# A change to a kernel

A Trainium2 kernel in raw Bass. Each change is traced through the code before it is run; then its result is given, and at the end why.

## The inputs

From the reference program:

~~~python
D_MODEL = 1024
BATCH = 1
SEQ = 1024
DEPTH = 2
N_MIXERS = 2
N_LRU_LAYERS = (DEPTH + N_MIXERS - 1) // N_MIXERS
N_RWKV_LAYERS = DEPTH // N_MIXERS
D_RNN = 1280
LRU_BLOCKS = 10
LRU_BLOCK = D_RNN // LRU_BLOCKS
CONV_WIDTH = 4
LRU_C = 8.0
LRU_MIN_RAD = 0.9
LRU_MAX_RAD = 0.999
RW_HEAD = 64
RW_HEADS = D_MODEL // RW_HEAD
LORA_DECAY = 64
LORA_AAA = 64
LORA_MV = 32
LORA_GATE = 160
N_SHIFT_MIX = 6
RW_GN_EPS = 64e-5
D_FF = ((8 * D_MODEL // 3 + 255) // 256) * 256
D_PLE = 256
RMS_EPS = 1e-6
_first_inputs = first_inputs
_narrow_inputs = first_inputs
DEPTH_2 = 1
CONV_WIDTH_2 = D_MODEL
CONV_SIZE = 31
SSM_WIDTH = D_MODEL // 2
SSM_GROUP = 16
SSM_GROUPS = SSM_WIDTH // SSM_GROUP
SSM_STATE = 64
DT_MIN = 0.001
DT_MAX = 0.1
LN_EPS = 1e-5
IN_SPLITS = (2 * CONV_WIDTH_2, CONV_WIDTH_2, SSM_WIDTH, SSM_WIDTH, D_MODEL, D_MODEL)
IN_WIDTH = sum(IN_SPLITS)
IN_OFFSETS = [int(v) for v in np.cumsum(IN_SPLITS)[:-1]]
_drawn_inputs = setup_inputs
def setup_inputs(seed=0):
    out = dict(first_inputs(seed))
    for name, value in second_inputs(seed + 1).items():
        if name != "x":
            out[name + "_2"] = value
    return out
def setup_inputs(seed=0):
    import zlib
    import numpy as np
    out = dict(_drawn_inputs(seed))
    spreads = {}
    factors = {'conv_b_2': 5.302,
     'conv_ln_gain_2': 3.648,
     'conv_ln_bias_2': 8.0,
     'ssm_lambda_re_2': 64.0,
     'ssm_lambda_im_2': 40.872,
     'ssm_log_dt_2': 44.208,
     'ssm_b_re_2': 57.296,
     'ssm_b_im_2': 58.672,
     'ssm_c_re_2': 58.928,
     'ssm_c_im_2': 56.64,
     'b_ssm_glu_2': 61.1,
     'post_norm_gain_2': 3.592}
    for name, (base, spread) in spreads.items():
        noise = np.random.default_rng([zlib.crc32(name.encode()), seed]).standard_normal(out[name].shape)
        drawn = base * np.exp(spread * noise) if base else spread * noise
        out[name] = jnp.asarray(drawn.astype(out[name].dtype))
    for name, factor in factors.items():
        out[name] = (out[name] * factor).astype(out[name].dtype)
    return out
~~~

## The kernel

This version passes the check below. Parts that the changes do not touch are left out, as marked.

~~~python
import numpy as np
import concourse.bass as bass
from concourse import mybir
from contextlib import ExitStack
P = 128
T = 1024
HALF = 512
D = 1024
DT = D // P
RNN = 1280
RT = RNN // P
FF = 2816
# ... lines 13 to 21 left out
CHUNK = 64
# ... lines 23 to 50 left out
    def passed(self, n):
        self.base += n
# ... lines 53 to 59 left out
def build(nc, A, out, stop=None, start=None):
# ... lines 61 to 64 left out
    with ctx:
# ... lines 66 to 119 left out
        pc = sb("rw_pc", [P, DT, T // CHUNK])
# ... lines 121 to 126 left out
        def after(name, n):
            s = sig(name)
            return s.sem, s.at(n)
        def tick(name, by=1):
            return sig(name).sem, by
        def passed(counts):
            for name, n in counts.items():
                sig(name).passed(n)
# ... lines 135 to 145 left out
        class Flow:
# ... lines 147 to 193 left out
            def hi(self, act, upto):
                while self.next_hi <= min(upto, len(self.strips) - 1):
# ... lines 196 to 201 left out
                    act.activation(self.slot(whi, n), self.raw[n], ACT.Copy).then_inc(*tick("w_hi"))
# ... lines 203 to 213 left out
            def half(self, turn, h):
                return ps[self.bank_of[turn]][:, h, :]
# ... lines 216 to 250 left out
            def passed(self):
                n, j = len(self.strips), len(self.loads)
                passed({"w_in_0": 16 * ((j + 1) // 2), "w_in_1": 16 * (j // 2), "w_hi": n, "w_lo": n, "w_mm": n})
                passed({f"ps_out_{a}": n for a, n in enumerate(self.uses)})
# ... lines 255 to 312 left out
        class Fast:
# ... lines 314 to 318 left out
            def quad(self, first, second, half, order=range(7)):
# ... lines 320 to 324 left out
                self.units.append({i: W.unit(self.block(self.SLOT[i], half).rearrange("p e (k n) -> p e k n", n=P), half, came[i])
                                   for i in order})
# ... lines 327 to 384 left out
            def copy_x(self, act, q, free):
# ... lines 386 to 388 left out
                act.activation(self.e[:, :, :].rearrange("p e n -> p (e n)"), self.W.flat(self.turns[q][0]), ACT.Copy)\
                   .then_inc(*tick("q_x"))
            def copy_p(self, act, q, free):
# ... lines 392 to 394 left out
                act.activation(self.s[:, :, :].rearrange("p e n -> p (e n)"), self.W.flat(self.turns[q][2]), ACT.Copy)\
                   .then_inc(*tick("q_p"))
            def copy_u(self, act, q, free):
                act.wait_ge(*after("w_mm", self.units[q][3] + 1))
                act.wait_ge(*free)
                act.activation(self.e[:, :, :].rearrange("p e n -> p (e n)"), self.W.flat(self.turns[q][0]), ACT.Copy)\
# ... lines 401 to 403 left out
            def passed(self):
                n = len(self.units)
                passed({f"q_in_{k}": 16 * n for k in range(4)})
                passed({"q_sum": 4 * n, "q_x": n, "q_p": n, "q_u": n, "q_c22": 2 * n, "q_7a": n})
        class FastOperand:
# ... lines 409 to 427 left out
            def high(self, act, i, j):
                act.wait_ge(*{0: after("n_raw", j + 1), 1: after("n_raw", 2 * j + 5), 4: after("n_raw", 2 * j + 6),
                              2: after("n_t", j + 1), 3: after("n_t", 2 * j + 6)}[i])
                act.activation(self.hx[i][:, j, :], self.lr[i][:, j, :], ACT.Copy).then_inc(*tick("n_hi"))
            def high_whole(self, act, i):
                act.wait_ge(*after("n_t", 16 if i == 6 else 20))
                act.activation(self.hx[i][:, :, :], self.lr[i][:, :, :], ACT.Copy).then_inc(*tick("n_hi"))
# ... lines 435 to 497 left out
            def passed(self):
                passed({"n_sq": DT, "n_sum": DT - 1, "n_raw": 12, "n_t": 20, "n_hi": 22, "n_lo": 12, "n_late": 4,
                        "n_norm": 1, "n_rms": 1})
        class LateOperand(FastOperand):
# ... lines 502 to 507 left out
            def high(self, act, i, j):
                act.wait_ge(*{0: after("n_raw", j + 1), 1: after("n_raw", j + 5), 2: after("n_t", j + 1)}[i])
                act.activation(self.hx[i][:, j, :], self.lr[i][:, j, :], ACT.Copy).then_inc(*tick("n_hi"))
            def high_whole(self, act, i):
                act.wait_ge(*(after("n_raw", 12) if i == 4 else after("n_t", {5: 8, 3: 12, 6: 16}[i])))
                act.activation(self.hx[i][:, :, :], self.lr[i][:, :, :], ACT.Copy).then_inc(*tick("n_hi"))
# ... lines 514 to 544 left out
            def passed(self):
                passed({"n_sq": DT, "n_sum": DT - 1, "n_raw": 12, "n_t": 16, "n_hi": 16, "n_lo": 12, "n_late": 4,
                        "n_norm": 1, "n_rms": 1})
        HX = dram("ffn_x", [len(FAST_GROUPS), 7, P, 4, HALF])
        class FastFeed:
            FIRST = (0, 2, 1, 3, 4, 5, 6)
            def __init__(self, W, l, fast, X, Z, lr, room):
                self.W, self.l, self.fast, self.X, self.Z, self.lr = W, l, fast, X, Z, lr
                self.p, self.ph, self.pl_, self.gate, self.up, self.g = room
                w_in, w_out = A[f"ffn_in{l}"], A[f"ffn_out{l}"]
# ... lines 555 to 567 left out
                for at, half in FAST_GROUPS:
                    for h in range(2):
                        cols = slice(at * P, (at + 2 * half) * P)
                        fast.quad(w_out[4 * h:4 * h + 2, :, cols], w_out[4 * h + 2:4 * h + 4, :, cols], half)
# ... lines 572 to 585 left out
            def emit(self, block, tail, ahead=3):
# ... lines 587 to 652 left out
                def _(act):
# ... lines 654 to 665 left out
                    def high(v, i):
                        act.wait_ge(*after(f"x7_in_{i}", 16 * v))
                        act.activation(part(hx, v, i), part(lr, v, i), ACT.Copy).then_inc(*tick("x7_hi"))
# ... lines 669 to 725 left out
                    act.activation(ph, p, ACT.Copy).then_inc(*tick("p_hi"))
# ... lines 727 to 874 left out
            def passed(self):
                n, out = self.inner, self.count - self.inner
                passed({"p_in": 16, "p_hi": 1, "p_lo": 1, "gate_act": DT, "ple_done": DT, "q_g": 2 * n, "q_silu": 2 * n,
                        "q_v": n, "q_h": 2 * n, "q_t": 4 * n, "hx_g": 32 * n, "hx_e": 16 * n, "hx_s": 16 * n,
                        "q_c11": out, "q_efree": out, "q_sfree": out, "x7_hi": 21, "x7_lo": 21})
                passed({f"x7_in_{i}": 48 for i in range(7)})
# ... lines 881 to 916 left out
            def passed(self):
                passed({"tail_sq": DT, "tail_sum": DT - 1, "tail_mean": 1, "tail_r": 1})
        R_ = dram("rwd_r", [DT, P, T])
        PAIRS = T // (2 * CHUNK)
        QD = dram("rw_arbkv", [PAIRS, P, DT, 5, 2 * CHUNK])
        def by_pair(m, j):
            return QD[:, :, m, j, :].rearrange("c p t -> p c t")
        def in_pairs(x):
            return x.rearrange("p (c t) -> p c t", t=2 * CHUNK)
# ... lines 926 to 933 left out
        class SsmPrepare:
# ... lines 935 to 963 left out
            def back(self, sp):
# ... lines 965 to 987 left out
            def step(self, act):
                act.wait_ge(*after("sp_in", 48))
                act.activation(self.v["dt"][:, :], self.lam[:, 2, :], ACT.Exp).then_inc(*tick("sp_dt"))
# ... lines 991 to 996 left out
            def states_out_of(self, act, c):
# ... lines 998 to 1001 left out
                act.activation(self.two[:, :, :].rearrange("p z n -> p (z n)"), W.flat(turn), ACT.Copy).then_inc(*W.out(turn))
# ... lines 1003 to 1020 left out
            def on_vector(self, dve):
# ... lines 1022 to 1024 left out
                V = {n: t[:, :] for n, t in v.items()}
# ... lines 1026 to 1168 left out
            def passed(self):
                passed({"sp_in": 48, "sp_dt": 1, "sp_angle": 1, "sp_mag": 1, "sp_sin": 2, "sp_chain": self.chain.n, "sp_rot": 1})
                passed({n: SU for n in ("sp_va", "sp_bt_mm", "sp_cq", "sp_gd_mm", "sp_gd")})
                passed({n: 16 * SU for n in ("sp_bt_out", "sp_cq_out", "sp_rot_out", "sp_gd_out")})
                passed({"h_kept": 16 * DT})
# ... lines 1174 to 1180 left out
        class ScanRoom:
            def __init__(self, at):
                self.G = at("sc_G", [P, 4, 2, DT, P], fp32, 32)
                self.Z = at("sc_Z", [P, 2, DT, HEAD], fp32, 64)
                self.ops = at("sc_ops", [P, DT, 5, 2 * CHUNK], fp32, 72)
                self.rt = at("sc_rt", [P, DT, 2 * CHUNK], fp32, 92)
                self.mask = at("sc_mask", [P, 2, CHUNK], fp32, 96)
                self.level = at("sc_level", [P, 5, CHUNK], fp32, 184.75)
                self.first = at("sc_first", [P, CHUNK], fp32, 96.5)
                self.eye = at("sc_eye", [P, CHUNK], fp32, 97)
                self.UV = at("sc_UV", [P, 4, 2, DT, HEAD], fp32, 97.25)
                self.XX = at("sc_XX", [P, 4, DT, CHUNK], fp32, 113.25)
                self.XT = at("sc_XT", [P, 3, 2, DT, CHUNK], fp32, 121.25)
                self.NT = at("sc_NT", [P, 5, DT, CHUNK], fp32, 133.25)
                self.Wt = [at(f"sc_Wt{l}", [P, DT, CHUNK], fp32, k) for l, k in enumerate((144.25, 146.25, 150.25, 68, 70))]
                self.grown = at("sc_grown", [P, DT, HEAD], fp32, 148.25)
                self.BK = at("sc_BK", [P, 4, 2, DT, HEAD], fp32, 152.25)
                self.at = at("sc_at", [P, DT, 2 * CHUNK], fp32, 172.25)
                self.S = at("sc_S", [P, 2, DT, HEAD], fp32, 176.25)
                early, late = at("sc_Gx", [P, 2, DT, CHUNK], fp32, 180.25), at("sc_Gy", [P, 2, DT, CHUNK], fp32, 168.25)
                self.Gx = [early[:, 0, :, :], early[:, 1, :, :], late[:, 0, :, :], late[:, 1, :, :]]
        class TimeMixIn:
# ... lines 1203 to 1324 left out
            def emit(self, block, last_read):
# ... lines 1326 to 1330 left out
                L = {n: (lambda z, x=x: x[:, z, :]) for n, x in self.late.items()}
                heads = const[:, 2, :]
                root = stage[2]
                def by_chunk(x):
                    return x.rearrange("p (c t) -> p c t", t=CHUNK)
# ... lines 1336 to 1357 left out
                def _(sp):
# ... lines 1359 to 1376 left out
                    def store(m):
# ... lines 1378 to 1380 left out
                        for i, (name, j) in enumerate((("ks", 0), ("aa", 2), ("rr", 1), ("ab", 3))):
                            sp.wait_ge(*after("op_q", 4 * m + i + 1))
                            if m == DT - 2:
                                sp.dma_start(scan.ops[:, m, j, :], L[name](z)[:, 0:2 * CHUNK])\
# ... lines 1385 to 1390 left out
                    def store_first_pair(m):
                        for i, (name, j) in enumerate((("ks", 0), ("aa", 2), ("rr", 1), ("ab", 3))):
                            sp.wait_ge(*after("op_q", 4 * m + i + 1))
                            src = r_tile(m) if name == "rr" else L[name](m % 2)
                            sp.dma_start(scan.ops[:, m, j, :], src[:, 0:2 * CHUNK]).then_inc(*tick("scan_in_b", 16))
# ... lines 1396 to 1412 left out
                    prepare.back(sp)
# ... lines 1414 to 1486 left out
                def _(act):
                    def x_high(z, k, src):
                        act.wait_ge(*x_free(z, k))
                        act.activation(xh[:, k, :], src, ACT.Copy).then_inc(*tick("tm_hi"))
# ... lines 1491 to 1509 left out
                    def hidden(j):
# ... lines 1511 to 1517 left out
                        act.activation(hid[j][0], p, ACT.Copy).then_inc(*tick("lora_hi"))
                    def put(key, turn, dst):
# ... lines 1520 to 1523 left out
                        act.activation(stage[j % 3], W.flat(turn), ACT.Copy).then_inc(*W.out(turn))
                        act.wait_ge(*W.freed(turn))
                        act.dma_start(dst, in_pairs(stage[j % 3])).then_inc(*tick(f"tm_out_{j % 3}", 16))
                    def put_gate(j):
# ... lines 1528 to 1531 left out
                        act.activation(gates_kept[j], W.flat(turn), ACT.Copy).then_inc(*W.out(turn))
                    def key_out(m):
# ... lines 1534 to 1541 left out
                        act.activation(L["ks"](z), W.flat(turn), ACT.Copy).then_inc(*W.out(turn))
# ... lines 1543 to 1559 left out
                    def powers(m):
# ... lines 1561 to 1568 left out
                        act.activation(pex[:, z, :, 1:1 + CHUNK], by_chunk(L["ss"](z)), ACT.Exp, scale=-DECAY).then_inc(*tick("op_p"))
                        act.wait_ge(*after("op_p", m + 1))
                        act.activation(L["ss"](z), L["ss"](z), ACT.Exp, scale=DECAY).then_inc(*tick("op_pi"))
                        act.activation(pc[:, m, :], pex[:, z, :, CHUNK], ACT.Copy).then_inc(*tick("op_pc"))
# ... lines 1573 to 1582 left out
                    prepare.step(act)
# ... lines 1584 to 1640 left out
                def _(dve):
# ... lines 1642 to 1702 left out
                    def finish_keys(m):
# ... lines 1704 to 1711 left out
                        dve.scalar_tensor_tensor(out=by_chunk(ks), in0=by_chunk(kk), scalar=-1.0, in1=pex[:, z, :, 0:CHUNK],
                                                 op0=ALU.mult, op1=ALU.mult).then_inc(*tick("op_q"))
                    def finish_rest(m):
# ... lines 1715 to 1721 left out
                        dve.tensor_tensor(by_chunk(rr), by_chunk(rr), pex[:, z, :, 1:1 + CHUNK], ALU.mult).then_inc(*tick("op_q"))
# ... lines 1723 to 1756 left out
                    dve.memset(reset[:, 0:T:CHUNK], 0.0).then_inc(*tick("op_consts"))
# ... lines 1758 to 1779 left out
            def passed(self):
                n = len(self.stored)
                passed({f"tm_out_{s}": 16 * ((n - s + 2) // 3) for s in range(3)})
                passed({"tm_x": DT, "tm_hi": 4 * DT, "tm_lo": 4 * DT, "mx_t": 3 * DT, "mx_x": 3 * DT, "x_free": 3 * (DT - 1),
                        "lora_act": 3, "lora_pre": 3, "lora_hi": 3, "lora_lo": 3, "w_scaled": 6, "tm_lead": 1, "op_consts": 3, "mu1": 2,
                        "op_q": 4 * DT, "g_mm": 6, "g_low": 2})
                passed({n: DT for n in ("sa_mm", "op_sq", "op_ab", "op_s", "op_p", "op_pi", "op_pc", "op_k2", "op_rk", "op_n2", "op_rksum",
                                        "op_log", "op_root", "op_kk", "op_b")})
                passed({f"op_{n}_in_{z}": 16 * DT // 2 for n in "rv" for z in range(2)})
                passed({f"op_out_{n}_{z}": 16 * DT // 2 for n in ("rr", "ks", "aa", "ab", "vv") for z in range(2)})
                passed({"op_out_rr_0": 16})
        @stage
        def first_layer():
            PART = (5, 5)
            with ExitStack() as c:
# ... lines 1795 to 1834 left out
                pex = at("op_p", [P, 2, T // CHUNK, 1 + CHUNK], fp32, 136)
# ... lines 1836 to 1843 left out
                Z = Operand(W, 1, "norm_ple0", zh, zl, rms[:, 0, :], up[:, :], gate[:, :], rms[:, 1, :])
# ... lines 1845 to 1874 left out
                with nc.Block() as block:
# ... lines 1876 to 1939 left out
                    def _(act):
# ... lines 1941 to 1953 left out
                        def y_high(n):
# ... lines 1955 to 1957 left out
                            act.activation(ys[n][0], raw_y[n], ACT.Copy).then_inc(*tick("y_hi"))
# ... lines 1959 to 2152 left out
                        dve.wait_ge(*after("w_mm", at_out[1][-1] + 1))
                    retire({f"h_in_{k}": 16 for k in range(DT)})
                    retire({n: RT for n in ("lru_mm", "lru_av", "lru_tz", "lru_e", "lru_ee", "lru_s", "lru_x", "lru_b", "lru_h", "y_done", "y_hi", "y_lo",
                                            "gelu", "rec_lead")})
                    retire({"par_in": 16, "gain_in": 16, "const_in": 16, "gw_in_0": 16 * RT, "gw_in_1": 16 * RT, "prep": chain_n.pop(), "prep_exp": 1,
                            "prep_log": 1, "eps": 1, "conv": 4 * RT})
                    F.emit(block, tail, 0)
                    M.emit(block, F.at_gate[-1])
                F.passed()
                fast.passed()
                Y.passed()
                M.passed()
                prepare.passed()
                tail.passed()
                W.passed()
                operands_passed(2)
        @stage
        def rwkv_scan(QD, pc, o, room):
            NC = T // CHUNK
            PAIRS = NC // 2
            LEVELS = 5
            RING = 4
            NTS = 5
            TURNS = 3
            smask, slevel, sfirst, seye, ops, rt, at = room.mask, room.level, room.first, room.eye, room.ops, room.rt, room.at
            G, BK, UV, XX, XT, Gx, NT, Wt, Z, S, grown = (room.G, room.BK, room.UV, room.XX, room.XT, room.Gx, room.NT, room.Wt, room.Z,
                                                           room.S, room.grown)
            bank = [ps[b // 2][:, b % 2, :] for b in range(8)]
            eight = [b.rearrange("p (m t) -> p m t", m=DT) for b in bank]
            four = [b.rearrange("p (m t) -> p m t", m=4) for b in bank]
            paired = [b.rearrange("p (e g t) -> p e g t", e=2, g=4) for b in bank]
# ... lines 2184 to 2189 stand in the diff
                return t.unsqueeze(1).to_broadcast([P, DT, CHUNK])
            def part(t, l, b):
                return t.rearrange("p m (g b c) -> p (m g) b c", b=2, c=2 << l)[:, :, b, :]
            def part_of_tile(t, l, b):
                return t.rearrange("p (g b c) -> p g b c", b=2, c=2 << l)[:, :, b, :]
            def part_of_two(t, l):
                return t.rearrange("p e (g b c) -> p e g b c", b=2, c=2 << l)[:, :, :, 0, :]
            def chunk(n):
                return 0 <= n < NC
            def step(n, j):
                c, l = n - STEPS[j][0], STEPS[j][1]
                return (c, l) if chunk(c) else None
            def before(n, j):
                return step(n, j - 1) if j > 0 else step(n - 1, 4)
            PERIODS = range(NC + 3)
            order, turned_order = {}, {}
            for n in PERIODS:
                for j in range(5):
                    if step(n, j) is not None:
                        order[step(n, j)] = len(order)
                        if STEPS[j][1] < LEVELS - 1:
                            turned_order[step(n, j)] = len(turned_order)
            def turned_in(n, j):
                if n % 2 == 0 and chunk(n):
                    return {2: (n // 2, "B"), 4: (n // 2, "V")}.get(j)
                if n % 2 == 1 and chunk(n + 1):
                    return {4: (n // 2 + 1, "K")}.get(j)
            turn, incs = {}, []
            def claim(key, by=1):
                turn[key] = len(incs)
                incs.append(by)
            def claim_score(n):
                for h in range(2):
                    for e in range(2):
                        claim(("score", n, h, e))
# ... lines 2225 to 2229 left out
            for n in PERIODS:
                if chunk(n - 3) and n - 3 < NC - 1:
                    claim(("S", n - 3))
                if chunk(n + 1):
                    claim_score(n + 1)
                if chunk(n - 2):
# ... lines 2236 to 2238 left out
                if chunk(n - 2):
# ... lines 2240 to 2253 left out
            def gone(key):
                t = turn[key]
                return after(f"ring_{t % RING}", used(t) + incs[t])
            with nc.Block() as block:
                @block.sync
                def _(sp):
# ... lines 2260 to 2262 left out
                    def load_a(p):
                        if p >= 1:
                            sp.wait_ge(*after("pe_Z", 2 * p))
                        sp.dma_start(at[:, :, :], QD[p, :, :, AT, :]).then_inc(*tick("at_in", 16))
                    def load_r(p):
                        if p >= 1:
                            sp.wait_ge(*after("pe_ys", 2 * p))
                        sp.dma_start(rt[:, :, :], QD[p, :, :, RTS, :]).then_inc(*tick("rt_in", 16))
# ... lines 2271 to 2275 left out
                    for p in range(PAIRS):
                        if p + 1 < PAIRS:
                            load(p + 1, AT, 2, "ops_in_ar", after("pe_score", 4 * p + 4))
                            load(p + 1, BT, 2, "ops_in_bk", after("pe_time", 3 * p + 2))
                            load(p + 1, VT, 1, "ops_in_v", after("pe_time", 3 * p + 3))
# ... lines 2281 to 2284 left out
                def _(pe):
                    def score(n):
                        x = ops[:, :, :, (n % 2) * CHUNK:(n % 2 + 1) * CHUNK]
                        for h in range(2):
# ... lines 2289 to 2295 left out
                            for e in range(2):
                                enter(pe, ("score", n, h, e))
                            for m in range(4 * h, 4 * h + 4):
                                for z, src in enumerate((BT, KT)):
                                    for e in range(2):
                                        r = half(1 - e if z == 0 else e)
                                        mm = pe.matmul(four[place(("score", n, h, e))][r, m - 4 * h, :].rearrange("p (j t) -> p j t", j=2),
                                                       x[half(e), m, src, :], x[half(e), m, AT:RTS + 1, :],
                                                       start=True, stop=True)
                            mm.then_inc(*tick("pe_score"))
                    def in_time(p, name):
# ... lines 2307 to 2315 left out
                        mm.then_inc(*tick("pe_time"))
                    def grow(w):
                        cw, lw = w
                        iw = order[w]
                        if lw == 0:
                            pe.wait_ge(*after("sc_turned", 2 * cw + 2))
                        else:
                            pe.wait_ge(*after("sc_XT", 2 * turned_order[cw, lw - 1] + 2))
                        pe.wait_ge(*after("sc_NT", iw + 1))
# ... lines 2325 to 2328 left out
                    def spread(x):
                        cx, lx = x
                        ix = order[x]
# ... lines 2332 to 2334 left out
                        for m in range(DT):
                            for e in range(2):
                                mx = pe.matmul(part_of_tile(eight[2 + ix % 2][half(e), m, :], lx, 1), Wt[lx][half(e), m, :],
                                               part_of_tile(XX[half(e), cx % 4, m, :], lx, 1), start=True, stop=True)
# ... lines 2339 to 2344 left out
                    def zed(n):
                        a = n % 2
                        pe.wait_ge(*gone(("score", n, 1, 1)))
                        pe.wait_ge(*gone(("time", n // 2, "V", 1)))
                        pe.wait_ge(*after("at_in", 16 * (n // 2 + 1)))
                        pe.wait_ge(*after("sc_S", n + 1))
                        enter(pe, ("Z", n))
                        for m in range(DT):
                            for e in range(2):
                                pe.matmul(eight[place(("Z", n))][half(e), m, :], G[half(e), n % 4, e, m, 0:CHUNK], UV[half(e), n % 4, e, m, :],
                                          start=True, stop=False)
                            for e in range(2):
                                mm = pe.matmul(eight[place(("Z", n))][half(e), m, :], at[half(e), m, a * CHUNK:(a + 1) * CHUNK], S[half(e), a, m, :],
                                               start=False, stop=True)
                        mm.then_inc(*tick("pe_Z"))
                    def u_step(n):
                        pe.wait_ge(*after("sc_XX", order[n, LEVELS - 1] + 1))
                        pe.wait_ge(*gone(("Z", n)))
                        enter(pe, ("U", n))
                        for m in range(DT):
                            for e in range(2):
                                mm = pe.matmul(eight[place(("U", n))][half(1 - e), m, :], XX[half(e), n % 4, m, :], Z[half(e), n % 2, m, :],
                                               start=True, stop=True)
                        mm.then_inc(*tick("pe_U"))
                    def state(n):
                        pe.wait_ge(*gone(("U", n)))
                        pe.wait_ge(*gone(("time", n // 2, "B", 1)))
# ... lines 2372 to 2377 left out
                    def out_of_state(n):
                        a = n % 2
                        enter(pe, ("y", n))
                        pe.wait_ge(*after("rt_in", 16 * (n // 2 + 1)))
                        pe.wait_ge(*after("sc_S", n + 1))
                        for m in range(DT):
                            for e in range(2):
                                mm = pe.matmul(eight[place(("y", n))][half(e), m, :], S[half(e), a, m, :], rt[half(e), m, a * CHUNK:(a + 1) * CHUNK],
                                               start=(m == 0), stop=False, skip_group_check=True)
                        mm.then_inc(*tick("pe_ys"))
                    def out_of_scores(n):
                        pe.wait_ge(*gone(("U", n)))
                        for m in range(DT):
                            for e in range(2):
                                mm = pe.matmul(eight[place(("y", n))][half(e), m, :], UV[:, n % 4, e, m, :],
                                               G[:, n % 4, e, m, CHUNK:2 * CHUNK], start=False, stop=(m == DT - 1), skip_group_check=True)
                        mm.then_inc(*tick("pe_y"))
                    score(0)
                    in_time(0, "K")
                    for n in PERIODS:
                        inverse(step(n, 0), before(n, 0))
                        if chunk(n - 3):
                            if n - 3 < NC - 1:
                                state(n - 3)
                            out_of_scores(n - 3)
                        inverse(step(n, 1), before(n, 1))
                        if chunk(n + 1):
                            score(n + 1)
                        inverse(step(n, 2), before(n, 2))
                        if chunk(n - 2):
                            zed(n - 2)
                        if turned_in(n, 2):
                            in_time(*turned_in(n, 2))
                        inverse(step(n, 3), before(n, 3))
                        if chunk(n - 2):
                            out_of_state(n - 2)
                        inverse(step(n, 4), before(n, 4))
                        if chunk(n - 2):
                            u_step(n - 2)
                        if turned_in(n, 4):
                            in_time(*turned_in(n, 4))
                @block.scalar
                def _(act):
                    def w_out(w):
                        if w is None:
                            return
                        c, l = w
                        i = order[w]
                        act.wait_ge(*after("pe_W", i + 1))
                        if c == 0:
                            act.wait_ge(*after("sc_zero", l + 1))
                        for q in range(2):
# ... lines 2430 to 2442 stand in the diff
                            act.wait_ge(*after("sc_NT", order[n - 4, LEVELS - 1] + 1))
                        for e in range(2):
                            act.activation(Gx[n % 4][half(1 - e), :, :], G[half(1 - e), n % 4, e, :, 0:CHUNK], ACT.Copy).then_inc(*tick("sc_raw"))
                    def time_out(p, name, e, a):
                        dst = UV if name == "V" else BK
                        act.wait_ge(*after("pe_time", 3 * p + 1 + ("K", "B", "V").index(name)))
                        if p >= 2:
                            act.wait_ge(*(after("pe_y", 2 * p - 2) if name == "V" else after("pe_S", 2 * p - 3 + a)))
                        act.activation(dst[half(1 - e if name == "B" else e), (2 * p + a) % 4, e, :, :],
                                       eight[place(("time", p, name, e))][half(a), :, :], ACT.Copy).then_inc(*out(("time", p, name, e)))
                    def z_out(n):
                        act.wait_ge(*after("pe_Z", n + 1))
                        if n == 0:
                            act.wait_ge(*after("op_out_ab_0", 0))
                        act.activation(Z[:, n % 2, :, :], eight[place(("Z", n))], ACT.Copy).then_inc(*out(("Z", n)))
                    def u_out(n):
                        act.wait_ge(*after("pe_U", n + 1))
                        act.activation(UV[half(1), n % 4, 0, :, :], eight[place(("U", n))][half(1), :, :], ACT.Copy)\
                           .then_inc(*out(("U", n)))
# ... lines 2462 to 2468 stand in the diff
                    for n in PERIODS:
                        p, even = n // 2, n % 2 == 0
                        w_out(step(n, 0))
                        if turned_in(n - 1, 4):
                            for e in range(2 if even else 1):
                                for a in ((1,) if even else (0, 1)):
                                    time_out(*turned_in(n - 1, 4), e, a)
                        if chunk(n - 3):
                            y_out(n - 3)
                        if not even and turned_in(n - 1, 4):
                            for a in range(2):
# ... lines 2480 to 2487 stand in the diff
                        if chunk(n + 1):
                            to_gx(n + 1)
# ... lines 2490 to 2499 stand in the diff
                            for e in range(2):
                                time_out(*turned_in(n, 4), e, 0)
                @block.gpsimd
                def _(pl):
                    def zero(l):
                        pl.wait_ge(*after(("op_out_ks_0", "op_out_ks_0", "op_out_ks_1", "op_out_ab_1", "op_out_ab_1")[l], 0))
# ... lines 2506 to 2521 stand in the diff
                          .then_inc(*tick("sc_NT"))
                    zero(0)
                    zero(1)
                    pl.wait_ge(*after("sc_const", 64))
                    begin(0)
                    for n in PERIODS:
                        for j in range(5):
                            level(step(n, j))
                            if n == 0 and j == 0:
                                for l in range(2, LEVELS):
                                    zero(l)
                        if chunk(n + 1):
                            begin(n + 1)
                @block.vector
                def _(dve):
                    def score_out(n):
                        if n == 3:
                            dve.wait_ge(*after("op_out_rr_1", 0))
                            dve.wait_ge(*after("op_out_vv_1", 0))
                        for h in range(2):
                            dve.wait_ge(*after("pe_score", 2 * n + h + 1))
                            if n >= 4 and h == 0:
                                dve.wait_ge(*after("pe_y", n - 3))
                            for e in range(2):
                                dve.tensor_tensor(G[:, n % 4, e, 4 * h:4 * h + 4, :], four[place(("score", n, h, e))],
                                                  smask[:, :, :].rearrange("p a t -> p (a t)").unsqueeze(1).to_broadcast([P, 4, P]),
                                                  ALU.mult).then_inc(*out(("score", n, h, e)))
                    def turn_over(n, name):
                        for e in range(2):
                            dve.transpose(XT[half(1 - e), n % TURNS, e, :, :].rearrange("p m t -> p (m t)"),
                                          XX[half(e), n % 4, :, :].rearrange("p m t -> p (m t)")).then_inc(*tick(name))
                    def turned(n):
                        dve.wait_ge(*after("sc_eye_added", n + 1))
                        if n >= TURNS:
                            dve.wait_ge(*after("pe_W", order[n - TURNS, LEVELS - 1] + 1))
                        turn_over(n, "sc_turned")
                    def x_out(x):
# ... lines 2559 to 2561 left out
                        k = order[x]
                        dve.wait_ge(*after("pe_XX", k + 1))
                        if l > 0:
                            dve.wait_ge(*after("sc_XX", order[n, l - 1] + 1))
                        mine = part(XX[:, n % 4, :, :], l, 1)
                        dve.tensor_tensor(mine, part(eight[2 + k % 2], l, 1), mine, ALU.add).then_inc(*tick("sc_XX"))
                        if l < LEVELS - 1:
                            dve.wait_ge(*after("sc_XX", k + 1))
                            turn_over(n, "sc_XT")
                    def u_out(n):
                        dve.wait_ge(*after("pe_U", n + 1))
                        dve.tensor_copy(UV[half(0), n % 4, 1, :, :], eight[place(("U", n))][half(0), :, :]).then_inc(*out(("U", n)))
                    def state_out(n):
                        a = n % 2
                        dve.wait_ge(*after("pe_S", n + 1))
                        dve.wait_ge(*after("sc_S", n + 1))
                        dve.tensor_tensor(grown[:, :, :], eight[place(("S", n))], S[:, a, :, :], ALU.add).then_inc(*out(("S", n)))
                        dve.wait_ge(*gone(("S", n)))
                        dve.tensor_tensor(S[:, 1 - a, :, :], grown[:, :, :], pc[:, :, n:n + 1].to_broadcast([P, DT, HEAD]), ALU.mult)\
                           .then_inc(*tick("sc_S"))
                    dve.memset(S[:, 0, :, :], 0.0).then_inc(*tick("sc_S"))
                    dve.memset(XT[:, :, :, :, :], 0.0).then_inc(*tick("sc_clear"))
                    dve.wait_ge(*after("sc_clear", 1))
                    dve.wait_ge(*after("sc_const", 64))
                    score_out(0)
                    turned(0)
                    for n in PERIODS:
                        x_out(before(n, 0))
                        if chunk(n - 3) and n - 3 < NC - 1:
                            state_out(n - 3)
                        x_out(before(n, 1))
                        if chunk(n + 1):
                            score_out(n + 1)
                        x_out(before(n, 2))
                        x_out(before(n, 3))
                        if chunk(n + 1):
                            turned(n + 1)
                        x_out(before(n, 4))
# ... lines 2600 to 2612 stand in the diff
                self.W, self.o, self.hi, self.lo, self.bn, self.rs, self.sq = W, o, hi, lo, bn, rs, sq
                self.xs = [(hi[:, k, :], lo[:, k, :]) for k in range(DT)]
                self.vars = [W.extra(k % 2) for k in range(4)]
                self.sums = [W.extra(2 + k % 2) for k in range(DT)]
                self.vars += [W.extra(2 + k % 2) for k in range(4, DT)]
                self.at = [W.strip(A["rw_o"][m, :, :], DT) for m in range(2)]
                self.at += [W.strip(A["rw_o"][m, :, :], DT) for m in range(2, DT)]
            def emit(self, block, Y, fast):
                W, o, at = self.W, self.o, self.at
                heads = const[:, 2, :]
                @block.sync
                def _(sp):
                    def load(k):
                        if k >= 3:
                            sp.wait_ge(*after("ro_b", k - 2))
                        sp.dma_start(self.bn[:, k % 3, :], BN[k, :, :]).then_inc(*tick(f"ro_bn_in_{k % 3}", 16))
                    def back(k):
                        sp.wait_ge(*after("ro_gated", k + 1))
                        m = GATE_AT[k]
                        sp.dma_start(H[:, m, :], HS_[m, :, :]).then_inc(*tick("h_back_a" if k < 6 else "h_back_b", 16))
                    W.load(sp, at[0])
                    load(0)
                    W.load(sp, at[1])
                    for k in range(1, DT):
                        load(k)
                        if k == 2:
                            W.load(sp, at[3])
                        if k >= 4:
                            back(k - 4)
                    for k in range(4, DT):
                        back(k)
# ... lines 2644 to 2679 left out
                def _(act):
# ... lines 2681 to 2695 left out
                    def high(k):
                        act.wait_ge(*after("ro_gated", k + 1))
                        act.activation(self.hi[:, k, :], o[:, k, :], ACT.Copy).then_inc(*tick("ro_hi"))
# ... lines 2699 to 2783 left out
            def passed(self):
                passed({n: DT for n in ("ro_sum", "ro_sq", "ro_var", "ro_root", "ro_n", "ro_b", "ro_gated", "ro_hi", "ro_lo")})
                passed({f"ro_bn_in_{k}": 16 * ((DT - k + 2) // 3) for k in range(3)})
                passed({"h_back_a": 16 * 6, "h_back_b": 16 * 2})
# ... lines 2788 to 2836 left out
            def passed(self):
                passed({"tail_sq": 2 * DT, "tail_sum": 2 * DT - 2, "tail_mean": 2, "tail_r": 2, "tail_g2": 2, "tail_weight": 1})
        ZC, GC, GS, XD = (dram(f"hyd_{n}", [DT, P, T]) for n in ("zc", "gc", "gs", "x"))
        U_, ZS = (dram(f"hyd_{n}", [SU, P, T]) for n in ("u", "zs"))
        class HybridIn:
            LEAD = TAPS - 1
            AT_ONCE = 7
            def __init__(self, W, xh, xl, tail, room):
# ... lines 2845 to 2848 left out
                self.order = []
                for k in range(DT):
                    self.order += [("cb", k), ("ca", k)]
                    cut = 3 if k < DT - 1 else len(others)
                    self.order += others[:cut]
# ... lines 2854 to 2856 left out
                for j, (kind, i) in enumerate(self.order):
                    self.at.append(W.strip(A["hybrid_in"][row[kind] + i, :, :], DT))
                    if j == len(self.order) - 4:
                        self.mean_turn = W.extra()
                    if j == len(self.order) - 2:
                        self.var_turn = W.extra()
                self.number = {key: n for key, n in zip(self.order, self.at)}
                self.stored = [key for key in self.order if key[0] not in ("ca", "cb")]
            def emit(self, block, last_read):
                W, order, at, number = self.W, self.order, self.at, self.number
# ... lines 2867 to 2872 left out
                func = {"zc": ACT.Silu, "u": ACT.Copy, "zs": ACT.Silu, "gc": ACT.Sigmoid, "gs": ACT.Sigmoid}
# ... lines 2874 to 2926 left out
                def _(act):
# ... lines 2928 to 2935 left out
                    for m in range(DT):
                        act.wait_ge(*after("x12", m + 1))
                        act.activation(xh[:, m, :], tmp[m % 2], ACT.Copy).then_inc(*tick("x12_hi"))
                    tail.scalar_root(act, 1)
                    for key, n in zip(order, at):
# ... lines 2941 to 2969 left out
                def _(dve):
# ... lines 2971 to 3029 left out
                    for key, n in zip(order, at):
# ... lines 3031 to 3064 left out
            def passed(self):
                passed({"x12": DT, "x12_hi": DT, "x12_lo": DT, "x_done": DT, "gain": 1, "cu_lead": 1,
                        "taps": (TAPS + 1) * DT, "ln_total": DT - 1, "ln_mean": 1, "ln_c": DT - 1, "ln_sq": DT,
                        "ln_squares": DT - 1, "ln_var": 1, "ln_root": 1, "ln_n": 4})
                passed({"sr_in": 16 * SU, "sb_in": 16 * SU, "su_in": 16 * SU})
                passed({f"x_out_{m}": 16 for m in range(DT)})
                passed({f"hy_out_{s}": 4 * len(self.stored) for s in range(4)})
        @stage
        def second_layer():
            with ExitStack() as c:
# ... lines 3075 to 3108 left out
                Z = Operand(W, 0, "norm_ple1", zh, zl, rms[:, 0, :], up[:, :], gate[:, :], rms[:, 1, :])
# ... lines 3110 to 3131 left out
        def hybrid():
            with ExitStack() as c:
# ... lines 3134 to 3157 left out
                with nc.Block() as block:
# ... lines 3159 to 3237 left out
                    def _(act):
# ... lines 3239 to 3246 left out
                        def y_high(m):
                            act.wait_ge(*after("glu_z", m + 1))
                            act.wait_ge(*after("w_mm", at_glu[-1] + 1))
                            act.activation(yh[:, m, :], y[:, m, :], ACT.Copy).then_inc(*tick("y_hi"))
                        def c_high(k):
                            act.wait_ge(*after("ln_y", k + 1))
                            act.activation(ch[:, k, :], H[:, k, :], ACT.Copy).then_inc(*tick("c_hi"))
# ... lines 3254 to 3270 left out
                        for m in range(DT):
                            W.hi(act, at_so[m] + 2)
                            act.wait_ge(*after("co_added", m + 1))
                            act.activation(mh[:, m, :], H[:, m, :], ACT.Copy).then_inc(*tick("m_hi"))
# ... lines 3275 to 3373 left out
        class SsmTail:
# ... lines 3375 to 3383 left out
            def high(self, act, m, y):
                act.wait_ge(*after("sy_t", m + 1))
                act.activation(self.yh[:, m, :], y[:, m, :], ACT.Copy).then_inc(*tick("y_hi"))
# ... lines 3387 to 3392 left out
        def ssm(block, at, early, y, tail):
# ... lines 3394 to 3420 left out
            def _(pe):
# ... lines 3422 to 3465 left out
                def back(k):
# ... lines 3467 to 3492 left out
                back(0)
                carried(1)
                within(2)
                back(1)
                carried(2)
                within(3)
                back(2)
                carried(3)
                back(3)
            @block.scalar
            def _(act):
                def turned(k):
                    act.wait_ge(*after("pe_ut", k + 1))
                    act.activation(ut[:, 8 * k:8 * k + 8, :].rearrange("p g c -> p (g c)"), flat[1], ACT.Copy).then_inc(*tick("su_t"))
                def states(k):
# ... lines 3508 to 3510 left out
                    act.activation(b[:, k % 2, :, :, :].rearrange("p z q c -> p (z q c)"), flat[2], ACT.Copy).then_inc(*tick("sb_b"))
                def chunks(k):
# ... lines 3513 to 3515 left out
                    act.activation(uc[:, k % 2, :, :, :].rearrange("p g j h -> p j g h"),
                                   flat[0].rearrange("p (j g h) -> p j g h", j=SC, g=8), ACT.Copy).then_inc(*tick("su_c"))
                def outputs(k):
# ... lines 3519 to 3521 left out
                    for e in range(2):
                        act.activation(yc[:, k, :, e:8:2, :].rearrange("p i q h -> p q i h"),
                                       ps[3 - k % 2][:, e, :].rearrange("p (q i h) -> p q i h", q=4, i=SC), ACT.Copy)\
# ... lines 3525 to 3611 left out
def scan_constants():
    i, t = np.meshgrid(np.arange(P) % CHUNK, np.arange(CHUNK), indexing="ij")
    def step(i, t, s):
        return (i // (2 * s) == t // (2 * s)) & (i % (2 * s) < s) & (t % (2 * s) >= s)
    return {"scan_mask": np.stack([i < t, i <= t], 1).astype(np.float32),
            "scan_level": np.stack([step(i, t, s) for s in (2, 4, 8, 16, 32)], 1).astype(np.float32),
            "scan_first": step(i, t, 1).astype(np.float32)}
# ... lines 3619 to 3661 left out
def kernel(**inputs):
# ... lines 3663 to 3666 left out
    for name, a in laid_out(inputs).items():
# ... lines 3668 to 3673 left out
~~~

## The check

Each version is built for the chip and then run in the instruction-level simulator with its race detector on. The run must end, and the outputs must be finite and agree with the reference within bounds. A version can fail by a data race, a semaphore race, a deadlock, NaN or inf, wrong values, a read of memory that it has not written, or a refusal by the build. The simulator fills memory that was never written with NaN and refuses most reads of bytes that still belong to an earlier tile.

## Change 1, to the kernel above

~~~diff
--- before.py
+++ after.py
@@ -2184,6 +2184,7 @@
             AT, RTS, BT, KT, VT = range(5)
             TURNED = {"B": BT, "K": KT, "V": VT}
             STEPS = ((0, 0), (1, 2), (2, 4), (0, 1), (1, 3))
+            LAG = {l: back for back, l in STEPS}
             def half(e):
                 return slice(e * HEAD, (e + 1) * HEAD)
             def by_m(t):
@@ -2430,13 +2431,8 @@
                             for e in range(2):
                                 act.activation(part_of_two(Wt[l][half(e), q:DT:2, :], l), part_of_two(paired[i % 2][half(q), e, :, :], l),
                                                ACT.Copy).then_inc(*tick("sc_W"))
-                    def to_xx(n):
+                    def to_gx(n):
                         act.wait_ge(*gone(("score", n, 1, 1)))
-                        if n >= 4:
-                            act.wait_ge(*after("pe_U", n - 3))
-                        for e in range(2):
-                            act.activation(XX[half(e), n % 4, :, :], G[half(1 - e), n % 4, e, :, 0:CHUNK], ACT.Copy).then_inc(*tick("sc_raw"))
-                    def to_gx(n):
                         if n == 2:
                             act.wait_ge(*after("op_out_aa_0", 0))
                         if n >= 4:
@@ -2462,7 +2458,6 @@
                     def y_out(n):
                         act.wait_ge(*after("pe_y", n + 1))
                         act.activation(o[:, :, n * CHUNK:(n + 1) * CHUNK], eight[place(("y", n))], ACT.Copy).then_inc(*out(("y", n)))
-                    to_xx(0)
                     to_gx(0)
                     for e in range(2):
                         time_out(0, "K", e, 0)
@@ -2480,8 +2475,6 @@
                                 time_out(*turned_in(n - 1, 4), 1, a)
                         w_out(step(n, 1))
                         w_out(step(n, 2))
-                        if chunk(n + 1):
-                            to_xx(n + 1)
                         if chunk(n - 2):
                             z_out(n - 2)
                         w_out(step(n, 3))
@@ -2490,10 +2483,10 @@
                         if turned_in(n, 2):
                             for a in range(2):
                                 time_out(*turned_in(n, 2), 0, a)
-                        w_out(step(n, 4))
                         if turned_in(n, 2):
                             for a in range(2):
                                 time_out(*turned_in(n, 2), 1, a)
+                        w_out(step(n, 4))
                         if chunk(n - 2):
                             u_out(n - 2)
                         if not even and turned_in(n, 4):
@@ -2506,16 +2499,26 @@
                         pl.memset(Wt[l][:, :, :], 0.0).then_inc(*tick("sc_zero"))
                     def begin(n):
                         x = XX[:, n % 4, :, :]
-                        pl.wait_ge(*after("sc_raw", 4 * n + 2))
-                        pl.tensor_tensor(x, x, by_m(sfirst[:, :]), ALU.mult).then_inc(*tick("sc_first"))
-                        pl.wait_ge(*after("sc_first", n + 1))
+                        pl.wait_ge(*gone(("score", n, 1, 1)))
+                        if n >= 4:
+                            pl.wait_ge(*after("pe_U", n - 3))
+                        if n == 0:
+                            pl.wait_ge(*after("sc_zero", 2))
+                        else:
+                            pl.wait_ge(*after("sc_NT", max(i for (c, l), i in order.items() if c + LAG[l] < n) + 1))
+                        for e in range(2):
+                            if e == 1:
+                                pl.wait_ge(*after("sc_first", 2 * n + 1))
+                            pl.tensor_tensor(XX[half(e), n % 4, :, :], G[half(1 - e), n % 4, e, :, 0:CHUNK], by_m(sfirst[:, :])[half(1 - e), :, :],
+                                             ALU.mult).then_inc(*tick("sc_first"))
+                        pl.wait_ge(*after("sc_first", 2 * n + 2))
                         pl.tensor_tensor(x, x, by_m(seye[:, :]), ALU.add).then_inc(*tick("sc_eye_added"))
                     def level(w):
                         if w is None:
                             return
                         n, l = w
                         i = order[w]
-                        pl.wait_ge(*after("sc_raw", 4 * n + 4))
+                        pl.wait_ge(*after("sc_raw", 2 * n + 2))
                         if i >= NTS:
                             pl.wait_ge(*after("pe_W", i - NTS + 1))
                         pl.tensor_tensor(NT[:, i % NTS, :, :], Gx[n % 4], by_m(slevel[:, l, :]), ALU.mult)\
@@ -2600,13 +2603,13 @@
                         if chunk(n - 2):
                             u_out(n - 2)
             passed({"sc_const": 64, "scan_in_a": 16, "scan_in_b": 144})
-            passed({"at_in": 16 * PAIRS, "rt_in": 16 * PAIRS, "pe_score": 2 * NC, "pe_time": 3 * PAIRS, "sc_raw": 4 * NC, "sc_turned": 2 * NC,
+            passed({"at_in": 16 * PAIRS, "rt_in": 16 * PAIRS, "pe_score": 2 * NC, "pe_time": 3 * PAIRS, "sc_raw": 2 * NC, "sc_first": 2 * NC, "sc_turned": 2 * NC,
                     "sc_XT": 2 * len(turned_order), "sc_zero": LEVELS})
             passed({n: 16 * (PAIRS - 1) for n in ("ops_in_ar", "ops_in_bk", "ops_in_v")})
             passed({f"ring_{b}": sum(incs[b::RING]) for b in range(RING)})
             passed({n: len(order) for n in ("pe_W", "pe_XX", "sc_NT", "sc_XX")})
             passed({"sc_W": 4 * len(order), "sc_clear": 1})
-            passed({n: NC for n in ("sc_first", "sc_eye_added", "pe_Z", "pe_U", "pe_ys", "pe_y", "sc_S")})
+            passed({n: NC for n in ("sc_eye_added", "pe_Z", "pe_U", "pe_ys", "pe_y", "sc_S")})
             passed({"pe_S": NC - 1})
         class TimeMixOut:
             def __init__(self, W, o, hi, lo, bn, rs, sq):
~~~

### Trace

1. The diff, hunk by hunk.
 - `LAG` is added: level to periods back.
 - Scalar: `to_xx` goes (its waits were ring and `pe_U`, its ticks `sc_raw`). `to_gx` now opens with `gone(("score", n, 1, 1))`.
 - Scalar: the calls `to_xx(0)` and `to_xx(n + 1)` go.
 - Scalar: `w_out(step(n, 4))` moves behind both `time_out` loops of `turned_in(n, 2)`.
 - Pool: `begin` waits on the ring, `pe_U`, `sc_zero` or `sc_NT`, then writes XX from G in two halves, each ticking `sc_first`. `level` waits for `sc_raw` 2n+2.
 - `passed`: `sc_raw` 2·NC, `sc_first` 2·NC.

2. Counts. `to_gx` ticks `sc_raw` once per e, so chunk n ends at 2n+2, which is what `level` waits for. With NC = 16 the total is 32 = 2·NC. `sc_first`: chunk 0 reaches 1 then 2, waits 2n+1 = 1 and 2n+2 = 2; chunk 7 reaches 15 and 16; chunk 15 reaches 31 and 32 = 2·NC. All these ticks come from Pool, and e=1 waits for e=0, so no tick can stand in for another. `sc_eye_added` keeps one per chunk.

3. `LAG` and the `sc_NT` wait. `LAG` is {0:0, 2:1, 4:2, 1:0, 3:1}. For n=1, entries with c + LAG < 1 are (0,0) order 0 and (0,1) order 1, so the wait is 2. Period 0 issues exactly those two. For n=2, period 1 adds (1,0), (0,2), (1,1), (0,3): orders 2 to 5, wait 6. `begin(n)` is issued at the end of period n-1, after all five `level` calls, and `order` counts by period, so the value is always the number already issued by Pool itself. For n=0 the wait is `sc_zero` 2 after `zero(0)`, `zero(1)`. None can hang on a later Pool instruction.

4. Are the G bytes written before Pool reads them? DVE's `score_out(n)` writes G[n%4] in the order h0e0, h0e1, h1e0, h1e1. The last one increments the ring semaphore awaited by `gone(("score", n, 1, 1))`. The Trainium skill says VectorE's queue is strict FIFO, and the completion of the last write stands behind the others. Columns 0:CHUNK of all eight m are covered by h=0 and h=1. The Scalar read in `to_gx` gets the same wait in its own right, replacing the one lost with `to_xx`.

5. Can DVE overwrite G while Pool reads it? `score_out(n+4)` waits for `pe_y` n+1. Before that DVE itself ran `turned(n)`, waiting for `sc_eye_added` n+1. The eye addition waits for `sc_first` 2n+2, so both G reads have finished. For n=0 this is `score_out(4)` in period 3, long after `turned(0)`. Scalar's `to_gx(n)` read is covered by `sc_raw`, then `sc_NT`, PE's `grow`, and the chain to U and `pe_y`. Closed.

6. XX reuse. `begin(4)` writes slot 0, last held by chunk 0. It waits for `pe_U` 1, thus `u_step(0)`, which itself waited for `sc_XX` of (0,4). The DVE transposes of chunk 0 precede that last `x_out` on DVE. `begin(15)` waits for `pe_U` 12, chunk 11, same slot 3. The guard equals the removed one, now on the engine that writes.

7. First writes of XX after the previous stage. XX spans 113.25 to 121.25 KiB. Does `begin(3)` lose a store wait that Scalar held? The old Scalar reached `to_xx(3)` after `to_gx(2)`, which waits for `op_out_aa_0`. Pool in period 2 runs `level((2,0))`, waiting for `sc_raw` 6, hence `to_gx(2)` and its wait; the ring wait for score 3 also follows DVE's waits for `op_out_rr_1` and `op_out_vv_1`. Slots 0 to 2 were formerly written before that `aa_0` wait, and the ring wait now precedes them equally. No store guard is dropped.

8. Operands on Pool. in0 is G on half(1-e), [64, 8, 64]; in1 is the broadcast mask sliced to the same half; out is XX on half(e), [64, 8, 64]. All are SBUF, fp32, starts 0 or 64, partition step in dim 0. Input and output halves differ. Does this involve another core's partitions? The Trainium skill's GPSIMD page warns that consecutive Pool instructions are no barrier between the cores, so an instruction reading what a different core wrote needs a semaphore. Here G comes from DVE behind the ring wait; e=1 waits for e=0; the eye addition waits for both. Earlier Pool writes are finished by the `sc_NT` or `sc_zero` wait. A refusal of shifted output halves is not stated in the skill; this remains the least supported point.

9. Mask values. `sfirst` depends on partition modulo CHUNK (`np.arange(P) % CHUNK`), so half(1-e) carries the same values as half(e). The old code copied G from half(1-e) to half(e), then multiplied by the mask of half(e). The product is identical. `sc_const` 64 is awaited before `begin(0)`.

10. Other waits lost with `to_xx`: Scalar's `pe_U`. `z_out(n-2)` rewrites Z[n%2], last read by `u_step(n-4)`. In period n-1 Scalar's `u_out(n-3)` waited for `pe_U` n-2, past the needed n-3. For n=4: `u_out(1)` in period 3 waited for 2; the need is 1. `to_gx` writes Gx behind its own `sc_NT` wait of order[n-4, 4]+1, and only Pool's `level` reads Gx.

11. The moved `w_out(step(n, 4))`. In even period n, PE issues `in_time(n/2, "B")` before `inverse(step(n, 3), …)`, so `pe_time` does not depend on the moved evacuation. For p=2, n=4: a=1 needs `pe_S` 2, from `state(1)` earlier in the same PE period. BK slots have their own guards. `w_out` uses the banks of `paired[i % 2]` and ticks `sc_W`, not the ring, so ring increments keep their order. For n=4, PE's ring entries for V wait on ring turns that the B time evacuations free, now sooner.

12. Deadlock through `begin(n+1)`? It needs score n+1 evacuated (DVE, before `turned(n+1)` in period n) and `pe_U` n-2 (period n-1 on PE). DVE's `turned(n+1)` needs `begin(n+1)`, which needs Pool's `level(step(n, 4))`, whose `pe_W` refers five orders back, to period n-1. For n=4, it refers to step(3,4). No link leads back to DVE work after `turned(5)`. The tail, n = 16 to 18, has no `begin`. No cycle.

13. Weighing: counts, reuse, order and progress all close. The riskiest new access is Pool's read of G into the opposite half of XX; `gone(("score", n, 1, 1))` closes the producer side, and `sc_first` 2n+2 closes the in-place addition. The remaining doubt is unseen rules for half-shifted Pool operands. The forecast is that it passes.

Verdict before the run: it passes the check (chance of passing: 85 in 100).

### Result

The version passed the check. It also gave the right result on a Trainium2 chip.

## Why change 1 passed

A near version failed with a data race:

~~~text
RaceCondition: Serialization hazard (Pool instruction with Q7 core 4 writing SBUF partitions 64-79 then Pool instruction with Q7 core 0 writing SBUF partitions 64-79): the earlier instruction is Pool instruction #242 and engine Pool is only synchronized with Pool instructions through #240 when the current instruction issues; two Q7 cores both reading, or both writing, the same 16 SBUF partitions at the same time can corrupt data and hang the Pool engine (seen on trn2 hardware). Make the Pool engine wait for the earlier instruction's completion before it issues the current one.
Earlier instruction:
[cut]
~~~

From that version to this one:

~~~diff
--- before.py
+++ after.py
@@ -2185,4 +2185,5 @@
             TURNED = {"B": BT, "K": KT, "V": VT}
             STEPS = ((0, 0), (1, 2), (2, 4), (0, 1), (1, 3))
+            LAG = {l: back for back, l in STEPS}
             def half(e):
                 return slice(e * HEAD, (e + 1) * HEAD)
@@ -2502,5 +2503,11 @@
                         if n >= 4:
                             pl.wait_ge(*after("pe_U", n - 3))
+                        if n == 0:
+                            pl.wait_ge(*after("sc_zero", 2))
+                        else:
+                            pl.wait_ge(*after("sc_NT", max(i for (c, l), i in order.items() if c + LAG[l] < n) + 1))
                         for e in range(2):
+                            if e == 1:
+                                pl.wait_ge(*after("sc_first", 2 * n + 1))
                             pl.tensor_tensor(XX[half(e), n % 4, :, :], G[half(1 - e), n % 4, e, :, 0:CHUNK], by_m(sfirst[:, :])[half(1 - e), :, :],
                                              ALU.mult).then_inc(*tick("sc_first"))
~~~

The new `begin` is the weak place. Its two multiplies each cover 64 partitions, while `level`, the memsets and the eye addition start at partition 0 and cover all 128. Pool cores are counted from the operand's start partition (settled fact). So core 4 writes 64-79 in a full-width instruction, and core 0 writes 64-79 in the e=1 multiply, whose output starts at 64. The message states the rule: two cores both reading, or both writing, the same 16 partitions at once is a hazard, even without shared bytes, and Pool must wait for the earlier completion.

The near version lacked the `sc_zero`/`sc_NT` wait. Its earlier instruction #242, with sync only through #240, is likely the memset of `zero(1)` ahead of `begin(0)`; the text is cut. Now `sc_zero` 2 covers both memsets. Later, `max(...) + 1` counts every `level` already issued: 2 for n=1, 6 for n=2. The last of these follows the previous eye addition and, for n=1, the memsets of levels 2 to 4, so each core is past them. In the other direction, `sc_first` 2n+2 holds the full-width eye addition behind both halves.

The e=1 wait for `sc_first` 2n+1 was added too, but the printed message does not show it is needed: both half instructions use core k for 16k and 64+16k. Dropping it alone: not run.

The trace in hindsight. Step 3, with the sentence in step 8 that earlier Pool writes are finished by the `sc_NT` or `sc_zero` wait, decided it; the values 2 and 6 recount correctly. The trace is incomplete on the cause: step 8 cites only the stale read between cores and never derives that the start at 64 puts core 0 on partitions 64-79, where core 4 of a full-width instruction writes. Step 13 accordingly names the G producer wait as the main guard, not the waits the near version lacked. The pass, with the right chip result, settles step 8's doubt about half-shifted Pool operands. Step 10's claim about who reads Gx, step 11's `pe_S` tick and bank use, and parts of steps 5, 6 and 12 on PE rest on left-out lines.

To carry over. When a Pool instruction is changed to start at a partition other than 0, recount which core touches each group of 16 partitions, and check that Pool waits for the completion of preceding Pool instructions with a different start, even where they use unrelated tiles.
